# A change to a kernel

A Trainium2 kernel in Tile for eight cores. Each change is traced through the code before it is run; then its result is given, and at the end why.

## The inputs

From the reference program:

~~~python
D_MODEL = 2048
BATCH = 1
SEQ = 256
DEPTH = 2
CHUNK = 64
D_MIX = D_MODEL
SSD_HEAD_DIM = 64
SSD_INNER = D_MIX // 2
SSD_HEADS = SSD_INNER // SSD_HEAD_DIM
SSD_GROUPS = 2
SSD_STATE = 128
SSD_CONV = 4
ATT_HEAD_DIM = 64
ATT_HEADS = (D_MIX // 4) // ATT_HEAD_DIM
ATT_KV_HEADS = 2
WINDOW = 128
WIN_CHUNKS = WINDOW // CHUNK
POOL_DIM = D_MIX // 4
POOL_WINDOWS = (2, 4, 8, 16)
POOL_GROUPS = len(POOL_WINDOWS)
POOL_GROUP_DIM = POOL_DIM // POOL_GROUPS
D_FF = 5632
FFN_CONV = 3
EPS = 1e-6
Z_COLS = SSD_INNER
XBC_COLS = SSD_INNER + 2 * SSD_GROUPS * SSD_STATE
DT_COLS = SSD_HEADS
Q_COLS = ATT_HEADS * ATT_HEAD_DIM
KV_COLS = ATT_KV_HEADS * ATT_HEAD_DIM
IN_COLS = Z_COLS + XBC_COLS + DT_COLS + Q_COLS + 2 * KV_COLS + POOL_DIM
MIX_OUT = SSD_INNER + Q_COLS + POOL_DIM
kernel_name = "hybrid_ssd_swa_pool_sandwich"
_drawn_inputs = setup_float32
def setup_float32(seed: int = 0) -> dict:
    key = jax.random.key(0)
    ks = jax.random.split(key, 24)
    f32 = jnp.float32
    nrm = lambda k, shape, sc: jax.random.normal(k, shape, f32) * sc
    dt0 = jnp.exp(jax.random.uniform(ks[5], (DEPTH, SSD_HEADS), f32, np.log(1e-3), np.log(1e-1)))
    return {
        "x": jax.random.normal(ks[0], (BATCH, SEQ, D_MODEL), f32),
        "norm_mix_pre": 1.0 + nrm(ks[1], (DEPTH, D_MODEL), 0.05),
        "w_in": nrm(ks[2], (DEPTH, D_MODEL, IN_COLS), D_MODEL ** -0.5),
        "conv_w": nrm(ks[3], (DEPTH, SSD_CONV, XBC_COLS), SSD_CONV ** -0.5),
        "conv_b": nrm(ks[4], (DEPTH, XBC_COLS), 0.01),
        "dt_bias": dt0 + jnp.log(-jnp.expm1(-dt0)),
        "a_log": jnp.log(jax.random.uniform(ks[6], (DEPTH, SSD_HEADS), f32, 1.0, 16.0)),
        "d_skip": 1.0 + nrm(ks[7], (DEPTH, SSD_HEADS), 0.1),
        "ssd_norm": 1.0 + nrm(ks[8], (DEPTH, SSD_INNER), 0.05),
        "attn_sinks": nrm(ks[9], (DEPTH, ATT_HEADS), 1.0),
        "pool_w": nrm(ks[10], (DEPTH, POOL_GROUPS, POOL_GROUP_DIM, POOL_GROUP_DIM), POOL_GROUP_DIM ** -0.5),
        "pool_scale": 1.0 + nrm(ks[11], (DEPTH, POOL_DIM), 0.1),
        "w_out": nrm(ks[12], (DEPTH, MIX_OUT, D_MODEL), MIX_OUT ** -0.5),
        "norm_mix_post": 1.0 + nrm(ks[13], (DEPTH, D_MODEL), 0.05),
        "norm_ffn_pre": 1.0 + nrm(ks[14], (DEPTH, D_MODEL), 0.05),
        "ffn_up": nrm(ks[15], (DEPTH, D_MODEL, 2 * D_FF), D_MODEL ** -0.5),
        "ffn_conv_w": nrm(ks[16], (DEPTH, FFN_CONV, 2 * D_FF), FFN_CONV ** -0.5),
        "ffn_conv_b": nrm(ks[17], (DEPTH, 2 * D_FF), 0.01),
        "ffn_down": nrm(ks[18], (DEPTH, D_FF, D_MODEL), D_FF ** -0.5),
        "norm_ffn_post": 1.0 + nrm(ks[19], (DEPTH, D_MODEL), 0.05),
    }
def setup_float32(seed=0):
    import zlib
    import numpy as np
    out = dict(_drawn_inputs(seed))
    spreads = {}
    factors = {'conv_b': 4.257, 'attn_sinks': 4.812, 'ffn_conv_b': 4.865}
    for name, (base, spread) in spreads.items():
        noise = np.random.default_rng([zlib.crc32(name.encode()), seed]).standard_normal(out[name].shape)
        drawn = base * np.exp(spread * noise) if base else spread * noise
        out[name] = __import__('jax').numpy.asarray(drawn.astype(out[name].dtype))
    for name, factor in factors.items():
        out[name] = (out[name] * factor).astype(out[name].dtype)
    return out
def setup_inputs():
    return {k: jnp.asarray(v).astype(jnp.bfloat16) for k, v in setup_float32(0).items()}
~~~

## The kernel

This version passes the check below.

~~~python
import numpy as np
import ml_dtypes
import concourse.bass as bass
from concourse import mybir
BF = mybir.dt.bfloat16
F32 = mybir.dt.float32
I32 = mybir.dt.int32
ALU = mybir.AluOpType
ACTF = mybir.ActivationFunctionType
AX = mybir.AxisListType
NC8 = 8
KT = 16
HT = 128
OT = 16
NEG = -1.0e30
EPS = 1e-6
ALL8 = ("core_a", "core_b", "hbm")
def input_shard_spec():
    return {
        "ffn_down": (None, ALL8, None),
        "dt_bias": (None, ALL8),
        "a_log": (None, ALL8),
        "d_skip": (None, ALL8),
        "attn_sinks": (None, ALL8),
        "ssd_norm": (None, ALL8),
        "pool_scale": (None, ALL8),
        "pool_w": (None, ("core_a", "core_b"), None, "hbm"),
    }
def _tables():
    p = np.arange(128)
    ident = np.eye(128, dtype=np.float32)
    tri = (p[:, None] <= p[None, :]).astype(np.float32)
    negm = np.where(p[:, None] <= p[None, :], 0.0, NEG).astype(np.float32)
    cb = np.concatenate([ident, tri, negm], axis=1).astype(ml_dtypes.bfloat16)
    pf = np.zeros((8, 128, 384 + 128), np.float32)
    pb = np.zeros((8, 128, 384), np.float32)
    for c in range(8):
        slope = 2.0 ** (-8.0 * (c + 1) / 8.0)
        for T in range(2):
            q = 128 * T + p[:, None]
            k = np.arange(128 * (T + 1))[None, :]
            dist = np.abs(q - k)
            dc = q // 64 - k // 64
            ok = (dc == 0) | (dc == 1)
            b = np.where(ok, -slope * dist, NEG)
            if T == 0:
                pf[c, :, 0:128] = b
            else:
                pf[c, :, 128:384] = b
        r = np.arange(8)
        pf[c, 0:8, 384:512] = (r // 4 == c // 4)[:, None].astype(np.float32)
        win = (2, 4, 8, 16)[c // 2]
        s = np.arange(256)[:, None]
        t = np.arange(256)[None, :]
        cnt = np.minimum(t + 1, win)
        P = np.where((s <= t) & (s > t - win), 1.0 / cnt, 0.0) - (s == t)
        pb[c, :, 0:128] = P[0:128, 0:128]
        pb[c, :, 128:256] = P[0:128, 128:256]
        pb[c, :, 256:384] = P[128:256, 128:256]
    return cb, np.concatenate([pf.astype(ml_dtypes.bfloat16), pb.astype(ml_dtypes.bfloat16)], axis=2)
def kernel(tc, ins, outs):
    nc = tc.nc
    cb_np, pc_np = _tables()
    cb_d = nc.inline_tensor(cb_np, name="cbd")
    pc_d = nc.inline_tensor(pc_np, name="pcd")
    pid = nc.sync.partition_id()
    pidg = nc.gpsimd.partition_id()
    pida = nc.scalar.partition_id()
    ga = nc.s_assert_within(pida >> 2, 0, 1, skip_runtime_bounds_check_because="partition_id is below 8")
    gg = nc.s_assert_within(pidg >> 2, 0, 1, skip_runtime_bounds_check_because="partition_id is below 8")
    gs = nc.s_assert_within(pid >> 2, 0, 1, skip_runtime_bounds_check_because="partition_id is below 8")
    gh = nc.s_assert_within(pid >> 1, 0, 3, skip_runtime_bounds_check_because="partition_id is below 8")
    V, S, G = nc.vector, nc.scalar, nc.gpsimd
    class Ordered:
        def matmul(self, *a, **k):
            return tc.keep_in_program_order(nc.tensor.matmul(*a, **k))
        def transpose(self, *a, **k):
            return tc.keep_in_program_order(nc.tensor.transpose(*a, **k))
    T_ = Ordered()
    from contextlib import ExitStack
    es = ExitStack()
    with es:
        cpool = es.enter_context(tc.sbuf_pool(name="const", bufs=1))
        wpool = es.enter_context(tc.sbuf_pool(name="wts", bufs=1))
        xp = es.enter_context(tc.sbuf_pool(name="xchg", bufs=1))
        sp = es.enter_context(tc.sbuf_pool(name="work", bufs=2))
        st = es.enter_context(tc.sbuf_pool(name="stat", bufs=2))
        pmm = es.enter_context(tc.psum_pool(name="pmm", bufs=4))
        psm = es.enter_context(tc.psum_pool(name="psm", bufs=4))
        def mm_tile(dt=F32, shape=(128, 512)):
            return pmm.tile(list(shape), dt, name="mm", tag="mm")
        def sm_tile(dt=F32, shape=(128, 512)):
            return psm.tile(list(shape), dt, name="sm", tag="sm")
        rA = [xp.tile([128, 8, KT * OT], BF, name=f"rA{h}") for h in range(2)]
        rG = [xp.tile([128, 8, KT, OT], BF, name=f"rG{h}") for h in range(2)]
        rS = [xp.tile([8, HT], F32, name=f"rS{h}") for h in range(2)]
        hC = [xp.tile([128, KT, HT], BF, name=f"hC{h}") for h in range(2)]
        cc = es.enter_context(tc.collective(
            replica_groups=[list(range(8))],
            shared_outs=[t[:] for t in rA + rG + rS + hC], sems=20))
        S.preload_act_table_set("natural_log_exp_and_others")
        xt = [sp.tile([128, 2048], BF, name=f"xt{h}", tag="send") for h in range(2)]
        xo = sp.tile([2 * OT, 2048], BF, name="xo", tag="so")
        cb = cpool.tile([128, 384], BF, name="cb")
        trif = cpool.tile([128, 128], F32, name="trif")
        identf = cpool.tile([128, 128], F32, name="identf")
        onesf = cpool.tile([128, 128], F32, name="onesf")
        onesb = cpool.tile([128, 128], BF, name="onesb")
        pk = cpool.tile([128, 896], BF, name="pk")
        maskf = cpool.tile([8, 128], F32, name="maskf")
        pf, pb = pk[:, 0:512], pk[:, 512:896]
        rN = cpool.tile([128, 128], BF, name="rN")
        r2 = cpool.tile([64, 128], BF, name="r2")
        rF = sp.tile([8, 1408], BF, name="rF", tag="so")
        srow = cpool.tile([1, 16], BF, name="srow")
        identb, trib, negm = (cb[:, i * 128:(i + 1) * 128] for i in range(3))
        V.memset(onesb[:], 1.0)
        V.memset(onesf[:], 1.0)
        V.memset(r2[32:34, :], 0.0)
        epst = cpool.tile([128, 1], F32, name="epst")
        V.memset(epst[:], EPS)
        nc.sync.dma_start(xt[0][:], ins["x"][0, 0:HT, :])
        DA, DG = nc.scalar.dma_start, G.dma_start
        DA(cb[:], cb_d[:])
        norms = ("norm_mix_pre", "norm_mix_post", "norm_ffn_pre", "norm_ffn_post")
        cw = ins["conv_w"].rearrange("l t c -> (l t) c")
        offs_a = (pida * 128, ga * 128 + 1024, ga * 128 + 1280)
        offs_g = (pidg * 128, gg * 128 + 1024, gg * 128 + 1280)
        def nrow(D, i):
            D(rN[32 * i:32 * i + 32, :], ins[norms[i]].rearrange("l (k p) -> (l k) p", p=128))
        nrow(DA, 0)
        for j in range(3):
            DA(r2[8 * j:8 * j + 8, :], cw[:, bass.ds(offs_a[j], 128)])
        for j in range(3):
            DG(r2[24 + 2 * j:26 + 2 * j, :], ins["conv_b"][:, bass.ds(offs_g[j], 128)])
        for i in range(1, 4):
            nrow(DG, i)
        DG(r2[30:32, :], ins["ssd_norm"][:, :])
        DG(r2[32:34, 64:128], ins["pool_scale"][:, :])
        for i, (nm, n) in enumerate((("dt_bias", 4), ("a_log", 4), ("d_skip", 4), ("attn_sinks", 2))):
            DG(srow[0:1, 4 * i:4 * i + n], ins[nm].rearrange("l h -> (l h)").unsqueeze(0))
        DG(pk[:], pc_d[bass.ds(pidg, 1), :, :].rearrange("o p f -> (o p) f"))
        for h in range(2):
            DG(xo[OT * h:OT * h + OT, :], ins["x"][0, bass.ds(pidg * OT + h * HT, OT), :])
        FFC = ((0, 0, 704), (704, 5632 + 640, 64), (768, 5632, 640))
        fw = ins["ffn_conv_w"].rearrange("l t c -> (l t) c")
        for d0, s0, n in FFC:
            DG(rF[0:6, d0:d0 + n], fw[:, bass.ds(pidg * 704 + s0, n)])
            DG(rF[6:8, d0:d0 + n], ins["ffn_conv_b"][:, bass.ds(pidg * 704 + s0, n)])
        Wl = []
        bulk = []
        def wdma(dst, src, depth):
            i = nc.sync.dma_start(dst, src)
            if depth and len(bulk) >= depth:
                tc.add_manual_dep(i.ins, bulk[-depth], mybir.DependencyInfo(
                    mybir.DependencyClass.Sync, mybir.DependencyReason.DATA), reason="bulk load depth")
            bulk.append(i.ins.name)
        def load_in(l):
            W = {}
            Wl.append(W)
            win = ins["w_in"][l, :, :].rearrange("(k p) c -> p k c", p=128)
            dep = 3 if l else 0
            def col(name, off, n, dst=None, c0=0, parts=4):
                t = dst if dst is not None else wpool.tile([128, KT, n], BF, name=f"w_{name}", tag=f"w_{name}")
                st_ = KT // parts
                for i in range(parts):
                    wdma(t[:, i * st_:(i + 1) * st_, c0:c0 + n], win[:, i * st_:(i + 1) * st_, bass.ds(off, n)], dep)
                return t
            g = gs
            W["x"] = col("x", pid * 128 + 1024, 128)
            if l == 0:
                nc.sync.dma_start(xt[1][:], ins["x"][0, HT:2 * HT, :])
            vud = wpool.tile([128, KT, 194], BF, name="w_vud", tag="w_vud")
            W["B"] = col("B", g * 128 + 2048, 128)
            col("dt", pid * 2 + 2560, 2, dst=vud, c0=192, parts=1)
            W["C"] = col("C", g * 128 + 2304, 128)
            col("v", g * 64 + 3216, 64, dst=vud, c0=0, parts=2)
            col("u", gh * 128 + 3344, 128, dst=vud, c0=64)
            W["vud"] = vud
            W["z"] = col("z", pid * 128, 128)
            qk = wpool.tile([128, KT, 128], BF, name="w_qk", tag="w_qk")
            col("q", pid * 64 + 2576, 64, dst=qk, c0=0, parts=2)
            col("k", g * 64 + 3088, 64, dst=qk, c0=64, parts=2)
            W["qk"] = qk
            pw = wpool.tile([128, 64], BF, name="w_pw", tag="w_pw")
            wdma(pw[:], ins["pool_w"][l, 0, :, :], dep)
            W["pw"] = pw
        def load_o(l):
            W, dep = Wl[l], 3 if l else 4
            wo = [wpool.tile([128, 2048], BF, name=f"w_o{i}", tag=f"w_o{i}") for i in range(2)]
            for i in range(2):
                c = slice(1024 * i, 1024 * i + 1024)
                wdma(wo[1][0:64, c], ins["w_out"][l, bass.ds(pid * 64 + 1024, 64), c], dep)
                wdma(wo[1][64:128, c], ins["w_out"][l, bass.ds(pid * 64 + 1536, 64), c], dep)
            for i in range(2):
                c = slice(1024 * i, 1024 * i + 1024)
                wdma(wo[0][:, c], ins["w_out"][l, bass.ds(pid * 128, 128), c], dep)
            W["o"] = wo
        def load_up(l):
            W, dep = Wl[l], 3 if l else 4
            up = ins["ffn_up"][l, :, :].rearrange("(k p) c -> p k c", p=128)
            u0 = wpool.tile([128, KT, 512], BF, name="w_ua", tag="w_ua")
            u1 = wpool.tile([128, KT, 896], BF, name="w_ub", tag="w_ub")
            for k in range(0, KT, 4):
                for gv in range(2):
                    wdma(u0[:, k:k + 4, 256 * gv:256 * gv + 256], up[:, k:k + 4, bass.ds(pid * 704 + 5632 * gv, 256)], dep)
            for k in range(0, KT, 2):
                wdma(u1[:, k:k + 2, 0:448], up[:, k:k + 2, bass.ds(pid * 704 + 256, 448)], dep)
                if k % 8 == 0:
                    wdma(u1[:, k:k + 8, 448:512], up[:, k:k + 8, bass.ds(pid * 704 + (5632 + 640), 64)], dep)
                wdma(u1[:, k:k + 2, 512:896], up[:, k:k + 2, bass.ds(pid * 704 + (5632 + 256), 384)], dep)
            W["up"] = {}
            for j in range(2):
                W["up"][j], W["up"][6 + j] = (u0, 128 * j), (u0, 256 + 128 * j)
            for j in range(2, 6):
                W["up"][j] = (u1, 128 * (j - 2))
            for j in range(8, 11):
                W["up"][j] = (u1, 512 + 128 * (j - 8))
        def load_dn(l):
            W, dep = Wl[l], 3 if l else 4
            dns = []
            for k in range(6):
                n = 128 if k < 5 else 64
                t = wpool.tile([128, 2048], BF, name=f"w_dn{k}", tag=f"w_dn{k}") if k < 5 else dn5
                for i in range(2):
                    c = slice(1024 * i, 1024 * i + 1024)
                    wdma(t[0:n, c], ins["ffn_down"][l, 128 * k:128 * k + n, c], dep)
                dns.append(t)
            W["dn"] = dns
        dn5 = cpool.tile([128, 2048], BF, name="dn5")
        V.memset(dn5[64:128, :], 0.0)
        act5 = [cpool.tile([128, HT], BF, name=f"act5_{h}") for h in range(2)]
        for h in range(2):
            V.memset(act5[h][64:128, :], 0.0)
        load_in(0)
        load_o(0)
        load_up(0)
        load_dn(0)
        pcN = cpool.tile([128, 128], F32, name="pcN")
        pc2 = cpool.tile([128, 34], F32, name="pc2")
        pcF = cpool.tile([128, 11, 8], F32, name="pcF")
        scf = cpool.tile([128, 16], F32, name="scf")
        nega = cpool.tile([128, 4], F32, name="nega")
        dg = [cpool.tile([128, 12, 128], BF, name=f"diag{l}") for l in range(2)]
        def gcol(nm, l):
            return pcN[:, nm * 32 + l * 16:nm * 32 + l * 16 + 16]
        def make_diag(l):
            for j in range(3):
                for t in range(4):
                    c = 8 * j + 4 * l + t
                    V.tensor_scalar(dg[l][:, 4 * j + t, :], identb, pc2[:, c:c + 1], None, op0=ALU.mult)
        ps = sm_tile(BF, (128, 32))
        T_.transpose(ps[:], rN[0:32, :], identb[0:32, 0:32])
        V.tensor_copy(pcN[:, 0:32], ps[:])
        def params_mix():
            V.tensor_copy(trif[:], trib)
            ps = sm_tile(BF, (128, 34))
            T_.transpose(ps[:], r2[0:34, :], identb[0:34, 0:34])
            V.tensor_copy(pc2[:], ps[:])
            make_diag(0)
            ps = sm_tile(F32, (128, 16))
            T_.matmul(ps[:, 0:14], onesb[0:1, :], srow[0:1, 0:14], start=True, stop=True)
            for hd in range(2):
                T_.matmul(ps[64 * hd:64 * hd + 64, 14:16], onesb[0:1, 0:64],
                          srow[0:1, 8 + hd:12:2], start=True, stop=True)
            V.tensor_copy(scf[:], ps[:])
            S.activation(nega[:], scf[:, 4:8], ACTF.Exp)
        def params_rest():
            tc.keep_in_program_order(V.tensor_copy(maskf[:], pf[0:8, 384:512]))
            ps = sm_tile(BF, (128, 128))
            T_.transpose(ps[:], rN[:], identb)
            V.tensor_copy(pcN[:, 32:128], ps[:, 32:128])
            ps = sm_tile(BF, (128, 11, 8))
            for j in range(11):
                T_.transpose(ps[:, j, :], rF[:, 128 * j:128 * j + 128], identb[0:8, 0:8])
            V.tensor_copy(pcF[:], ps[:])
            make_diag(1)
            ps = sm_tile(BF, (128, KT, 2 * OT))
            for k in range(KT):
                T_.transpose(ps[:, k, :], xo[:, k * 128:(k + 1) * 128], identb[0:2 * OT, 0:2 * OT])
            for h in range(2):
                V.tensor_copy(xres[h][:], ps[:, :, OT * h:OT * h + OT])
        xres = [cpool.tile([128, KT, OT], F32, name=f"xres{h}") for h in range(2)]
        raw = [cpool.tile([128, 3 + 256], BF, name=f"raw{j}") for j in range(3)]
        for j in range(3):
            V.memset(raw[j][:, 0:3], 0.0)
        xbc = [cpool.tile([128, 3, HT], BF, name=f"xbc{h}") for h in range(2)]
        kT = cpool.tile([64, 256], BF, name="kT")
        vu = [cpool.tile([128, 192], BF, name=f"vu{h}") for h in range(2)]
        xdt = [cpool.tile([128, 2, 64], BF, name=f"xdt{h}") for h in range(2)]
        la = [cpool.tile([128, 2], F32, name=f"la{h}") for h in range(2)]
        laB = [cpool.tile([128, 2, 128], F32, name=f"laB{h}") for h in range(2)]
        ncum = [cpool.tile([128, 2], F32, name=f"ncum{h}") for h in range(2)]
        halo = cpool.tile([128, 11, 2], F32, name="halo")
        def rsqrt(ss, shape, scale, name):
            y = st.tile(list(shape), F32, name=f"y_{name}", tag=f"y_{name}")
            S.activation(y[:], ss, ACTF.Ln, scale=scale, bias=epst[0:shape[0], :])
            S.activation(y[:], y[:], ACTF.Exp, scale=-0.5)
            return y
        def bk(ap):
            return ap.unsqueeze(2).to_broadcast([128, KT, OT])
        def bt(ap):
            return ap.unsqueeze(1).to_broadcast([128, KT, OT])
        def col_sum(sq):
            ps = sm_tile(F32, (128, OT))
            for k in range(KT):
                T_.matmul(ps[:], onesb[:], sq[:, k, :], start=(k == 0), stop=(k == KT - 1))
            return ps
        nsem = [0]
        def next_sem():
            s = cc.sems[nsem[0]]
            nsem[0] += 1
            return s
        def a2a(h, src):
            s = next_sem()
            inc = cc.remote_dma_broadcast_einops(rA[h][:], src[:], remote_sem=s, rearrange="R p S f -> S p R f")
            cc.wait_inc(s, inc, acquire=[rA[h][:]])
        def ag(h, src):
            s = next_sem()
            inc = cc.remote_dma_broadcast_einops(rG[h][:], src[:], remote_sem=s, repeat="R p k t -> S p R k t")
            cc.wait_inc(s, inc, acquire=[rG[h][:]])
        def sigmoid(x, shape):
            sg = sp.tile(list(shape), F32, name="sg", tag=f"sg{shape[1]}")
            x_ = x if len(x.shape) == 3 else x.unsqueeze(1)
            S.activation(sg[:], x_, ACTF.Exp, scale=-1.0)
            S.activation(sg[:], sg[:], ACTF.Ln, bias=1.0)
            S.activation(sg[:], sg[:], ACTF.Exp, scale=-1.0)
            return sg
        def mixer(l, h):
            W = Wl[l]
            c0, c1 = HT * h, HT * (h + 1)
            nk = HT * (h + 1)
            sink = scf[:, 12 + l:13 + l]
            def proj(w):
                ps = mm_tile(F32, (128, HT))
                for k in range(KT):
                    if l:
                        T_.matmul(ps[:].rearrange("p (r t) -> p r t", r=8), w[:, k, :], rG[h][:, :, k, :],
                                  start=(k == 0), stop=(k == KT - 1))
                    else:
                        T_.matmul(ps[:], w[:, k, :], hC[h][:, k, :], start=(k == 0), stop=(k == KT - 1))
                return ps
            def ev(o, i_):
                if l == 0:
                    V.tensor_tensor(o, i_, rrow[h][:], op=ALU.mult)
                else:
                    S.activation(o, i_, ACTF.Copy)
            for j, nm in enumerate(("x", "B", "C")):
                ps = proj(W[nm])
                if l and j == 0:
                    for i in range(2):
                        V.tensor_copy(hC[h][:, 8 * i:8 * i + 8, :].rearrange("p k (r t) -> p k r t", r=8),
                                      rG[h][:, :, 8 * i:8 * i + 8, :].rearrange("p r k t -> p k r t"))
                if l == 0 and j == 0:
                    pre2(h)
                ev(raw[j][:, 3 + c0:3 + c1], ps[:])
                if l == 0 and h == 0 and j == 0:
                    params_mix()
                if l == 0 and h == 1 and j == 2:
                    params_rest()
                yield 1.05, 0.0, True, (11.0, 16.0, 20.5)[j] if l == 0 else 0.0
            psv = mm_tile(F32, (128, 194))
            for k in range(KT):
                T_.matmul(psv[:], hC[h][:, k, :], W["vud"][:, k, :], start=(k == 0), stop=(k == KT - 1))
            xb = st.tile([128, 2], F32, name="xb", tag="xb")
            if l == 0:
                V.scalar_tensor_tensor(xb[:], psv[:, 192:194], rcol[h][:], scf[:, 0:2], op0=ALU.mult, op1=ALU.add)
            else:
                V.tensor_tensor(xb[:], psv[:, 192:194], scf[:, 2 * l:2 * l + 2], op=ALU.add)
            ab = st.tile([128, 2], F32, name="ab", tag="ab")
            V.scalar_tensor_tensor(ab[:], xb[:], -1.0, xb[:], op0=ALU.mult, op1=ALU.min)
            e = st.tile([128, 2], F32, name="e", tag="e")
            S.activation(e[:], ab[:], ACTF.Exp)
            S.activation(e[:], e[:], ACTF.Ln, bias=1.0)
            dtv = st.tile([128, 2], F32, name="dtv", tag="dtv")
            V.scalar_tensor_tensor(dtv[:], xb[:], 0.0, e[:], op0=ALU.max, op1=ALU.add)
            V.scalar_tensor_tensor(la[h][:], dtv[:], -1.0, nega[:, 2 * l:2 * l + 2], op0=ALU.mult, op1=ALU.mult)
            V.tensor_copy(laB[h][:], la[h][:].unsqueeze(2).to_broadcast([128, 2, 128]))
            S.activation(vu[h][:], psv[:, 0:192], ACTF.Copy, scale=rcol[h][:] if l == 0 else 1.0)
            yield 1.6, 0.0, False
            xb3 = sp.tile([128, 3, HT], F32, name="xb3", tag="xb3")
            for j in range(3):
                ps = sm_tile(F32, (128, HT))
                for t in range(4):
                    T_.matmul(ps[:], dg[l][:, 4 * j + t, :], raw[j][:, c0 + t:c0 + t + HT], start=(t == 0), stop=(t == 3))
                V.tensor_scalar(xb3[:, j, :], ps[:], pc2[:, 24 + 2 * j + l:25 + 2 * j + l], -40.0, op0=ALU.add, op1=ALU.max)
            sg = sigmoid(xb3[:], (128, 3, HT))
            V.tensor_tensor(xbc[h][:], xb3[:], sg[:], op=ALU.mult)
            xsT, Ct = xbc[h][:, 0, :], xbc[h][:, 2, :]
            yield 0.8, 0.0, True, 23.5 if l == 0 else 0.0
            pz = proj(W["z"])
            zc = sp.tile([128, HT], F32, name="zc", tag="zc")
            if l == 0:
                V.tensor_tensor(zc[:], pz[:], rrow[h][:], op=ALU.mult)
                V.tensor_scalar(zc[:], zc[:], -40.0, None, op0=ALU.max)
            else:
                V.tensor_scalar(zc[:], pz[:], -40.0, None, op0=ALU.max)
            yield 1.05, 0.0, False
            while h and ("ssd", l) not in done:
                yield 0.0, 0.3, False
            pcum = sm_tile(F32, (128, 2))
            if h:
                T_.matmul(pcum[:], onesf[:], la[0][:], start=True, stop=False)
            T_.matmul(pcum[:], trif[:], la[h][:], start=(h == 0), stop=True)
            V.tensor_scalar(ncum[h][:], pcum[:], -1.0, None, op0=ALU.mult)
            prow = sm_tile(F32, (128, 2, 128))
            for hd in range(2):
                if h:
                    T_.matmul(prow[:, hd, :], laB[0][:, hd, :], onesf[:], start=True, stop=False)
                T_.matmul(prow[:, hd, :], laB[h][:, hd, :], trif[:], start=(h == 0), stop=True)
            arg = sp.tile([128, 2, HT], F32, name="arg", tag="arg")
            V.tensor_tensor(arg[:], prow[:], negm.unsqueeze(1).to_broadcast([128, 2, 128]), op=ALU.add)
            decs = []
            for sblk in range(h + 1):
                dec = sp.tile([128, 2, HT], F32, name="dec", tag=f"dec{sblk}")
                src = arg if sblk == h else prow
                for hd in range(2):
                    S.activation(dec[:, hd, :], src[:, hd, :], ACTF.Exp, bias=ncum[sblk][:, hd:hd + 1])
                decs.append(dec)
            pp = sm_tile(F32, (128, HT))
            if h:
                T_.matmul(pp[:], vu[0][:, 64:192], pb[:, 128:256], start=True, stop=False)
                T_.matmul(pp[:], vu[1][:, 64:192], pb[:, 256:384], start=False, stop=True)
            else:
                T_.matmul(pp[:], vu[0][:, 64:192], pb[:, 0:128], start=True, stop=True)
            ppb = sp.tile([128, HT], BF, name="ppb", tag="ppb")
            S.activation(ppb[:], pp[:], ACTF.Copy)
            yield 0.9, 0.0, True, 26.8 if l == 0 else 0.0
            pqk = proj(W["qk"])
            if l == 0 and h == 1:
                load_in(1)
            qT = sp.tile([64, HT], BF, name="qT", tag="qT")
            if l == 0:
                V.tensor_tensor(qT[:], pqk[0:64, :], rrow[h][0:64, :], op=ALU.mult)
                V.tensor_tensor(kT[:, c0:c1], pqk[64:128, :], rrow[h][64:128, :], op=ALU.mult)
            else:
                V.tensor_copy(qT[:], pqk[0:64, :])
                S.activation(kT[:, c0:c1], pqk[64:128, :], ACTF.Copy)
            yield 1.05, 0.0, False
            px = sm_tile(BF, (128, 128))
            T_.transpose(px[:], xsT, identb)
            V.tensor_tensor(xdt[h][:], px[:].rearrange("p (h c) -> p h c", h=2),
                            dtv[:].unsqueeze(2).to_broadcast([128, 2, 64]), op=ALU.mult)
            M = []
            for sblk in range(h + 1):
                pcb = sm_tile(F32, (128, HT))
                T_.matmul(pcb[:], xbc[sblk][:, 1, :], Ct, start=True, stop=True)
                m = sp.tile([128, 2, HT], BF, name=f"M{sblk}", tag=f"M{sblk}")
                V.tensor_tensor(m[:], decs[sblk][:], pcb[:].unsqueeze(1).to_broadcast([128, 2, HT]), op=ALU.mult)
                M.append(m)
            sg = sigmoid(zc[:], (128, 1, HT))
            sz = sp.tile([128, HT], F32, name="sz", tag="sz")
            V.tensor_tensor(sz[:], zc[:], sg[:, 0, :], op=ALU.mult)
            if not h:
                done.add(("ssd", l))
            cat = sp.tile([128, HT], BF, name="cat", tag="cat")
            pS = sm_tile(F32, (128, 256))
            T_.matmul(pS[:, 0:nk], qT[:], kT[:, 0:nk], start=True, stop=True)
            s = sp.tile([128, 256], F32, name="s", tag="s")
            bias = pf[:, 0:128] if h == 0 else pf[:, 128:384]
            V.scalar_tensor_tensor(s[:, 0:nk], pS[:, 0:nk], 0.125, bias, op0=ALU.mult, op1=ALU.add)
            yield 0.4, 0.5, False
            py = sm_tile(F32, (128, HT))
            for hd in range(2):
                for sblk in range(h + 1):
                    T_.matmul(py[64 * hd:64 * hd + 64, :], xdt[sblk][:, hd, :], M[sblk][:, hd, :],
                              start=(sblk == 0), stop=(sblk == h))
            yv = sp.tile([128, HT], F32, name="yv", tag="yv")
            V.scalar_tensor_tensor(yv[:], xsT, scf[:, 14 + l:15 + l], py[:], op0=ALU.mult, op1=ALU.add)
            yg = sp.tile([128, HT], F32, name="yg", tag="yg")
            V.tensor_tensor(yg[:], sz[:], yv[:], op=ALU.mult)
            sq = sp.tile([128, HT], BF, name="sqy", tag="sqy")
            S.activation(sq[:], yg[:], ACTF.Square)
            nm = st.tile([128, 1], F32, name="nm", tag="nm")
            V.tensor_reduce(nm[:], s[:, 0:nk], axis=AX.X, op=ALU.max)
            V.tensor_scalar(nm[:], nm[:], sink, -1.0, op0=ALU.max, op1=ALU.mult)
            den = st.tile([128, 1], F32, name="den", tag="den")
            p = s
            S.activation(p[:, 0:nk], s[:, 0:nk], ACTF.Exp, bias=nm[:], accum_out=den[:])
            es_ = st.tile([128, 1], F32, name="es", tag="es")
            S.activation(es_[:], sink, ACTF.Exp, bias=nm[:])
            pm = sm_tile(F32, (128, HT))
            T_.matmul(pm[64:128, :], W["pw"][:], ppb[:], start=True, stop=True)
            V.tensor_scalar(cat[64:128, :], pm[64:128, :], pc2[64:128, 32 + l:33 + l], None, op0=ALU.mult)
            yield 0.4, 0.8, False
            pss = sm_tile(F32, (1, HT))
            T_.matmul(pss[:], onesb[:, 0:1], sq[:], start=True, stop=True)
            ssr = sp.tile([1, HT], F32, name="ssr", tag="ssr")
            V.tensor_copy(ssr[:], pss[:])
            sem = next_sem()
            inc = cc.remote_dma_broadcast_einops(rS[h][:], ssr[:], remote_sem=sem, repeat="R p f -> S (R p) f")
            cc.wait_inc(sem, inc, acquire=[rS[h][:]])
            V.tensor_tensor(den[:], den[:], es_[:], op=ALU.add)
            V.reciprocal(den[:], den[:])
            pbf = sp.tile([128, 256], BF, name="pbf", tag="pbf")
            V.tensor_scalar(pbf[:, 0:nk], p[:, 0:nk], den[:], None, op0=ALU.mult)
            yield 0.1, 0.6, False
            ppt = sm_tile(BF, (128, 2, HT))
            for b in range(h + 1):
                T_.transpose(ppt[:, b, :], pbf[:, 128 * b:128 * b + 128], identb)
            pT = sp.tile([128, 2, HT], BF, name="pT", tag="pT")
            V.tensor_copy(pT[:, 0:h + 1, :], ppt[:, 0:h + 1, :])
            yield 0.2, 0.4, False
            po = sm_tile(F32, (64, HT))
            for b in range(h + 1):
                T_.matmul(po[:], vu[b][:, 0:64], pT[:, b, :], start=(b == 0), stop=(b == h))
            S.activation(cat[0:64, :], po[:], ACTF.Copy)
            yield 0.1, 0.8, False
            pt = sm_tile(F32, (128, HT))
            T_.matmul(pt[:], maskf[:], rS[h][:], start=True, stop=True)
            r = rsqrt(pt[:], (128, HT), 1.0 / 512, "s")
            yn = sp.tile([128, HT], BF, name="yn", tag="yn")
            V.scalar_tensor_tensor(yn[:], yg[:], pc2[:, 30 + l:31 + l], r[:], op0=ALU.mult, op1=ALU.mult)
            yield 0.2, 1.0, False
            send = sp.tile([128, 8, KT, OT], BF, name="send", tag="send")
            for k4 in range(4):
                ps = mm_tile(F32, (128, 512))
                for i in range(4):
                    k = 4 * k4 + i
                    T_.matmul(ps[:, i * 128:(i + 1) * 128], W["o"][1][:, k * 128:(k + 1) * 128], cat[:], start=True, stop=False)
                    T_.matmul(ps[:, i * 128:(i + 1) * 128], W["o"][0][:, k * 128:(k + 1) * 128], yn[:], start=False, stop=True)
                evac(send, k4, ps)
            a2a(h, send[:].rearrange("p s k t -> p s (k t)"))
            if l == 0 and h == 1:
                load_o(1)
            yield 2.1, 4.2, False
        def evac(send, k4, ps):
            o = send[:, :, 4 * k4:4 * k4 + 4, :].rearrange("p s k t -> p k s t")
            i_ = ps[:].rearrange("p (k s t) -> p k s t", k=4, s=8)
            if k4 == 3:
                V.tensor_copy(o[:, 0:2], i_[:, 0:2])
                S.activation(o[:, 2:4], i_[:, 2:4], ACTF.Copy)
            elif k4 % 2:
                V.tensor_copy(o, i_)
            else:
                S.activation(o, i_, ACTF.Copy)
        def norm_step(l, h, which, last=False):
            gpost = gcol(1 if which == 0 else 3, l)
            pm = sm_tile(F32, (128, KT, OT))
            for r in range(8):
                T_.matmul(pm[:].rearrange("p k t -> p (k t)"), identb, rA[h][:, r, :], start=(r == 0), stop=(r == 7))
            sq = st.tile([128, KT, OT], BF, name="sq", tag="sq")
            S.activation(sq[:], pm[:], ACTF.Square)
            mg = sp.tile([128, KT, OT], F32, name="mg", tag="mg")
            V.tensor_tensor(mg[:], pm[:], bk(gpost), op=ALU.mult)
            yield 1.3, 0.6, False
            ps = col_sum(sq)
            r1 = rsqrt(ps[:], (128, OT), 1.0 / 2048, "c")
            V.tensor_tensor(mg[:], mg[:], bt(r1[:]), op=ALU.mult)
            if last:
                xf = sp.tile([128, KT * OT], BF, name="hs", tag="hs")
                for q in range(2):
                    V.tensor_tensor(xf[:, 128 * q:128 * q + 128].rearrange("p (t k) -> p t k", t=OT),
                                    xres[h][:, q::2, :].rearrange("p k t -> p t k"),
                                    mg[:, q::2, :].rearrange("p k t -> p t k"), op=ALU.add)
                xfin[h] = xf
                yield 0.5, 1.6, False
                return
            V.tensor_tensor(xres[h][:], xres[h][:], mg[:], op=ALU.add)
            gpre = gcol(2, l) if which == 0 else gcol(0, l + 1)
            sq = st.tile([128, KT, OT], BF, name="sq", tag="sq")
            S.activation(sq[:], xres[h][:], ACTF.Square)
            xg = sp.tile([128, KT, OT], F32, name="mg", tag="mg")
            V.tensor_tensor(xg[:], xres[h][:], bk(gpre), op=ALU.mult)
            yield 0.5, 2.0, False
            ps = col_sum(sq)
            r2 = rsqrt(ps[:], (128, OT), 1.0 / 2048, "c")
            hs = sp.tile([128, KT, OT], BF, name="hs", tag="hs")
            V.tensor_tensor(hs[:], xg[:], bt(r2[:]), op=ALU.mult)
            ag(h, hs)
            yield 0.5, 3.8, True
        def ffn(l, h):
            W = Wl[l]
            hT = rG[h]
            def w(t, j):
                return pcF[:, j, 3 * l + t:3 * l + t + 1]
            while h and ("up", l) not in done:
                yield 0.0, 0.3, True
            if h:
                corr = st.tile([128, 11, 2], F32, name="corr", tag="corr")
                ctmp = st.tile([128, 11], F32, name="ctmp", tag="ctmp")
                w0 = pcF[:, :, 3 * l]
                w1 = pcF[:, :, 3 * l + 1]
                V.tensor_tensor(corr[:, :, 0], halo[:, :, 1], w1, op=ALU.mult)
                V.tensor_tensor(ctmp[:], halo[:, :, 0], w0, op=ALU.mult)
                V.tensor_tensor(corr[:, :, 0], corr[:, :, 0], ctmp[:], op=ALU.add)
                V.tensor_tensor(corr[:, :, 1], halo[:, :, 1], w0, op=ALU.mult)
            act = [sp.tile([128, HT], BF, name=f"act{i}", tag=f"act{i}") for i in range(5)] + [act5[h]]
            def tile_conv(j, c):
                wt, o = W["up"][j]
                ps = mm_tile(F32, (128, HT))
                for k in range(KT):
                    T_.matmul(ps[:].rearrange("p (r t) -> p r t", r=8), wt[:, k, o:o + 128],
                              hT[:, :, k, :], start=(k == 0), stop=(k == KT - 1))
                S.activation(c, ps[:], ACTF.Identity, scale=w(2, j), bias=pcF[:, j, 6 + l:7 + l])
                V.scalar_tensor_tensor(c[:, 1:HT], ps[:, 0:HT - 1], w(1, j), c[:, 1:HT], op0=ALU.mult, op1=ALU.add)
                V.scalar_tensor_tensor(c[:, 2:HT], ps[:, 0:HT - 2], w(0, j), c[:, 2:HT], op0=ALU.mult, op1=ALU.add)
                if h:
                    V.tensor_tensor(c[:, 0:2], c[:, 0:2], corr[:, j, :], op=ALU.add)
                else:
                    V.tensor_copy(halo[:, j, :], ps[:, HT - 2:HT])
            for b in range(3):
                cg = sp.tile([128, 2, HT], F32, name="cg", tag="cg")
                cv = sp.tile([128, 2, HT], F32, name="cv", tag="cv")
                for i in range(2):
                    tile_conv(2 * b + i, cg[:, i, :])
                    yield 1.05, 0.0, True
                V.tensor_scalar(cg[:], cg[:], -7.0, None, op0=ALU.max) if b < 2 else [
                    V.tensor_scalar(cg[:, 0, :], cg[:, 0, :], -7.0, None, op0=ALU.max),
                    V.tensor_copy(cv[0:64, 1, :], cg[64:128, 1, :]),
                    V.tensor_scalar(cg[0:64, 1, :], cg[0:64, 1, :], -7.0, None, op0=ALU.max)]
                u = sp.tile([128, 2, HT], F32, name="u", tag="u")
                if b < 2:
                    views = [(cg[:], u[:])]
                else:
                    views = [(cg[:, 0, :], u[:, 0, :]), (cg[0:64, 1, :], u[0:64, 1, :])]
                for x_, u_ in views:
                    S.activation(u_, x_, ACTF.Square)
                    V.tensor_scalar(u_, u_, 0.0713548162726, 1.59576912161, op0=ALU.mult, op1=ALU.add)
                    V.tensor_tensor(u_, u_, x_, op=ALU.mult)
                    S.activation(u_, u_, ACTF.Exp, scale=-1.0)
                    S.activation(u_, u_, ACTF.Ln, bias=1.0)
                    S.activation(u_, u_, ACTF.Exp, scale=-1.0)
                for i in range(2):
                    j = 2 * b + i
                    n = 128
                    if j < 5:
                        tile_conv(6 + j, cv[:, i, :])
                        yield 1.05, 0.0, True
                    else:
                        n = 64
                    V.tensor_tensor(cv[0:n, i, :], cv[0:n, i, :], cg[0:n, i, :], op=ALU.mult)
                    V.tensor_tensor(act[j][0:n, :], cv[0:n, i, :], u[0:n, i, :], op=ALU.mult)
            if l == 0 and h == 1:
                load_up(1)
            if not h:
                done.add(("up", l))
            send = sp.tile([128, 8, KT, OT], BF, name="send", tag="send")
            pss = [mm_tile(F32, (128, 512)) for _ in range(4)]
            for fs in ((0, 1, 2, 3), (4, 5)):
                for k4 in range(4):
                    for i in range(4):
                        k = 4 * k4 + i
                        for f in fs:
                            T_.matmul(pss[k4][:, i * 128:(i + 1) * 128], W["dn"][f][:, k * 128:(k + 1) * 128], act[f][:],
                                      start=(f == 0 and i == 0), stop=(f == 5 and i == 3))
                    if fs[0] == 4:
                        evac(send, k4, pss[k4])
                if fs[0] == 0:
                    yield 4.2, 0.0, False
            a2a(h, send[:].rearrange("p s k t -> p s (k t)"))
            if l == 0 and h == 1:
                load_dn(1)
            yield 2.1, 4.2, False
        def final(h):
            ps = sm_tile(BF, (128, 2, 128))
            for q in range(2):
                T_.transpose(ps[:, q, :], xfin[h][:, 128 * q:128 * q + 128], identb)
            so = sp.tile([128, 256], BF, name="hs", tag="hs")
            V.tensor_copy(so[:], ps[:].rearrange("p q c -> p (q c)"))
            rO = hC[h][:].rearrange("p (r k) t -> p r (k t)", r=8)
            sem = next_sem()
            inc = cc.remote_dma_broadcast_einops(rO, so[:], remote_sem=sem, repeat="R p f -> S p R f")
            cc.wait_inc(sem, inc, acquire=[rO])
            nc.sync.dma_start(outs[0][0, HT * h:HT * (h + 1), :].rearrange("(r t) (k c) -> (t k) r c", r=8, c=256), rO)
        rcol = [cpool.tile([128, 1], F32, name=f"rcol{h}") for h in range(2)]
        rrow = [sp.tile([128, HT], F32, name=f"rrow{h}", tag="cg") for h in range(2)]
        def pre(h):
            yield 0.0, 0.0, False, (0.0, 10.2)[h]
            for k4 in range(4):
                ps = sm_tile(BF, (128, 512))
                for i in range(4):
                    k = 4 * k4 + i
                    T_.transpose(ps[:, i * 128:(i + 1) * 128], xt[h][:, k * 128:(k + 1) * 128], identb)
                for i in range(4):
                    k = 4 * k4 + i
                    o = hC[h][:, k, :]
                    i_ = ps[:, i * 128:(i + 1) * 128]
                    if i % 2:
                        V.tensor_scalar(o, i_, pcN[:, k:k + 1], None, op0=ALU.mult)
                    else:
                        S.activation(o, i_, ACTF.Copy, scale=pcN[:, k:k + 1])
            if not h:
                V.tensor_copy(identf[:], identb)
            ssx = st.tile([128, 1], F32, name="ssx", tag="ssx")
            tc.keep_in_program_order(S.activation(xt[h][:], xt[h][:], ACTF.Square, accum_out=ssx[:]))
            y = rsqrt(ssx[:], (128, 1), 1.0 / 2048, "x")
            V.tensor_copy(rcol[h][:], y[:])
            rBs[h] = sp.tile([128, 128], F32, name="rB", tag="rB")
            V.tensor_copy(rBs[h][:], y[:].to_broadcast([128, 128]))
            yield 1.7, 0.6, True
        def pre2(h):
            ps = sm_tile(F32, (128, HT))
            rB = rBs[h]
            T_.matmul(ps[:], rB[:], identf[:], start=True, stop=True)
            V.tensor_copy(rrow[h][:], ps[:])
        done = set()
        rBs = [None, None]
        xfin = [None, None]
        def half(h):
            yield from pre(h)
            for l in range(2):
                yield from mixer(l, h)
                yield from norm_step(l, h, 0)
                yield from ffn(l, h)
                yield from norm_step(l, h, 1, last=(l == 1))
            final(h)
        gens = [half(0), half(1)]
        ready, bulky, pe = [4.5, 10.2], [False, False], 0.0
        while any(g is not None for g in gens):
            live = [i for i in range(2) if gens[i] is not None]
            i = min(live, key=lambda i: (max(ready[i], pe), bulky[i], i))
            t0 = max(ready[i], pe)
            try:
                cost, lat, nb, *at = next(gens[i])
            except StopIteration:
                gens[i] = None
                continue
            pe = t0 + cost
            ready[i] = max([pe + lat] + at)
            bulky[i] = nb
~~~

## The check

Each version is built for the chip and then run in the instruction-level simulator with its race detector on. The run must end, and the outputs must be finite and agree with the reference within bounds. A version can fail by a data race, a semaphore race, a deadlock, NaN or inf, wrong values, a read of memory that it has not written, or a refusal by the build. The simulator fills memory that was never written with NaN and refuses most reads of bytes that still belong to an earlier tile. Tile gives a tile its slot at its first write; tiles of one tag take their slots in the order in which the code first writes them, while other ready work may be reordered; a deadlock over slots is found when the kernel is built.

## Change 1, to the kernel above

~~~diff
--- before.py
+++ after.py
@@ -258,6 +258,7 @@
             T_.transpose(ps[:], r2[0:34, :], identb[0:34, 0:34])
             V.tensor_copy(pc2[:], ps[:])
             make_diag(0)
+        def params_scal():
             ps = sm_tile(F32, (128, 16))
             T_.matmul(ps[:, 0:14], onesb[0:1, :], srow[0:1, 0:14], start=True, stop=True)
             for hd in range(2):
@@ -352,10 +353,14 @@
                         V.tensor_copy(hC[h][:, 8 * i:8 * i + 8, :].rearrange("p k (r t) -> p k r t", r=8),
                                       rG[h][:, :, 8 * i:8 * i + 8, :].rearrange("p r k t -> p k r t"))
                 if l == 0 and j == 0:
-                    pre2(h)
-                ev(raw[j][:, 3 + c0:3 + c1], ps[:])
-                if l == 0 and h == 0 and j == 0:
-                    params_mix()
+                    ps0 = ps
+                else:
+                    if l == 0 and j == 1:
+                        pre2(h)
+                        ev(raw[0][:, 3 + c0:3 + c1], ps0[:])
+                    ev(raw[j][:, 3 + c0:3 + c1], ps[:])
+                if l == 0 and h == 0 and j:
+                    (params_mix, params_scal)[j - 1]()
                 if l == 0 and h == 1 and j == 2:
                     params_rest()
                 yield 1.05, 0.0, True, (11.0, 16.0, 20.5)[j] if l == 0 else 0.0
@@ -666,7 +671,10 @@
         rcol = [cpool.tile([128, 1], F32, name=f"rcol{h}") for h in range(2)]
         rrow = [sp.tile([128, HT], F32, name=f"rrow{h}", tag="cg") for h in range(2)]
         def pre(h):
-            yield 0.0, 0.0, False, (0.0, 10.2)[h]
+            yield 0.0, 0.0, False, (0.0, 9.8)[h]
+            ssx = st.tile([128, 1], F32, name="ssx", tag="ssx")
+            if h:
+                S.activation(rG[1][:].rearrange("p r k t -> p (r k t)"), xt[h][:], ACTF.Square, accum_out=ssx[:])
             for k4 in range(4):
                 ps = sm_tile(BF, (128, 512))
                 for i in range(4):
@@ -682,8 +690,8 @@
                         S.activation(o, i_, ACTF.Copy, scale=pcN[:, k:k + 1])
             if not h:
                 V.tensor_copy(identf[:], identb)
-            ssx = st.tile([128, 1], F32, name="ssx", tag="ssx")
-            tc.keep_in_program_order(S.activation(xt[h][:], xt[h][:], ACTF.Square, accum_out=ssx[:]))
+            if not h:
+                tc.keep_in_program_order(S.activation(xt[h][:], xt[h][:], ACTF.Square, accum_out=ssx[:]))
             y = rsqrt(ssx[:], (128, 1), 1.0 / 2048, "x")
             V.tensor_copy(rcol[h][:], y[:])
             rBs[h] = sp.tile([128, 128], F32, name="rB", tag="rB")
~~~

### Trace

1. Hunks in order.
 - Hunk 1 splits `params_mix`. The `scf` and `nega` part becomes `params_scal`, which uses one `sm` tile.
 - Hunk 2 holds the j=0 projection as `ps0` (tag `mm`, 4 banks). It moves `pre2(h)` and the write of `raw[0]` to j=1, and moves the two parameter functions to j=1 and j=2 of half 0.
 - Hunk 3 changes the start 10.2 to 9.8, creates `ssx` earlier, and for h=1 squares `xt[1]` into `rG[1]` before the transposes.
 - Hunk 4 keeps the old in-place square for h=0 only.

2. Trace order of the generators, since later steps rest on it. It starts with ready = [4.5, 10.2] and pe = 0.
 - Half 0's first yield leaves pe at 4.5. Its `pre` body costs 1.7, so pe = 6.2 and ready0 = 6.8.
 - Half 0 j=0 starts at 6.8, giving pe = 7.85 and ready0 = 11.0.
 - Half 1's first yield starts at 10.2, and `max([10.2, 9.8])` stays 10.2, so the new constant has no effect here.
 - Half 1's `pre` body gives pe = 11.9 and ready1 = 12.5.
 - Half 0 j=1 (at 11.9) gives pe = 12.95 and ready0 = 16.
 - Half 1 j=0 (12.95) gives pe = 14.0. Half 1 j=1 (14.0) gives pe = 15.05 and ready1 = 16.
 - The tie at 16 goes to half 0 j=2, giving pe = 17.05. Half 1 j=2 follows, giving pe = 18.1. Both halves are then ready at 20.5, and half 0 takes the `psv` stage first.

3. Are `scf` and `nega` traced before their first read? They are written in `params_scal` at half 0 j=2 (t=16). The first readers are the `xb` line and the `la` line of the `psv` stage, at 20.5 for both halves. `sink = scf[:, 12 + l:13 + l]` is only a view. Each producer precedes its reader in the trace, so the tracked dependency exists.

4. Are `pc2`, `dg[0]` and `trif` ready? `params_mix` runs at half 0 j=1. Outside `make_diag`, `pc2` and `dg[0]` are read first by the convolution after `psv`, and `trif` by `pcum` later still. `make_diag(1)` sits in `params_rest` at half 1 j=2, after `params_mix` at 11.9, so its `pc2` exists. The index `(params_mix, params_scal)[j - 1]` gives 0 for j=1 and 1 for j=2; j=0 is excluded by `and j`. No parameter call is lost.

5. Branches of the projection loop.
 - For l=0, j=0: `ps0 = ps`, with no evacuation.
 - For l=0, j=1: `pre2(h)`, then `ev(raw[0]..., ps0[:])`, then `ev(raw[1]..., ps[:])`.
 - For l=0, j=2: only `ev(raw[2]...)`.
 - For l=1: the condition `l == 0 and j == 0` is false, so every j reaches `ev(raw[j]...)`.
 - `ps0` is a local of each generator, so half 1 cannot overwrite half 0's. `pre2` has its own local `ps`, so the caller's `ps` is intact. `ev` reads `rrow[h]`, which is traced just above by `pre2`. All three raw tiles are still filled.

6. Can the held `ps0` exhaust the four `mm` banks? The `mm` tiles in order are: A = h0 j0, B = h0 j1, C = h1 j0, D = h1 j1, E = h0 j2, F = h1 j2.
 - At D at most A, B, C, D are live, which fits.
 - E needs one bank back. A and B are freed by VectorE after `pre2(0)`'s matmul, which lies after B and before C on the ordered TensorE stream. E therefore waits on nothing behind itself.
 - F needs another bank, and B is free by the same route. C and D are freed after `pre2(1)`, behind D and ahead of E.
 - `psv` of half 0 takes a seventh tile, with all of these already evacuable.
 No cycle forms.

7. The `sm` banks: `pre2(0)`'s tile now comes after the four transposes of `pre(1)`. Those are read by `V.tensor_scalar` and `S.activation` into `hC[1]`, which need `pcN[:, 0:32]` and `xt[1]`. Neither depends on `rrow[0]` or `raw[0]`. Does `xt[1]` need anything from TensorE? Its DMA is issued in `load_in(0)` with depth 0 around it, so no. The banks turn over.

8. `rB` has two slots, and `rBs[0]`, `rBs[1]` are its only two tiles. Both can stay live until their `pre2`, even though `pre(1)` is now traced before `pre2(0)` reads `rBs[0]`. `rrow[0]` and `rrow[1]` fill the two `cg` slots in the order h0 (11.9), h1 (14.0). The first later `cg` tile is in `ffn`, after `rrow`'s last readers in each mixer at l=0 are traced? That slot takeover rests on `rrow[0]`'s release, and `rrow[1]`'s last reader (`kT`) needs no tile of half 0's ffn beyond what was so before. The move of first writes changes neither last reader nor slot count.

9. New operand: `rG[1][:].rearrange("p r k t -> p (r k t)")` has 8·16·16 = 2048 bf16 per partition, equal to `xt[1]`'s 2048. The view is contiguous, starts at partition 0, lies in SBUF, and ScalarE may write SBUF. `ssx` is fp32 [128,1] as before. Both `Square` calls write it before `rsqrt` reads it, so no NaN enters. Tag `ssx` has two tiles and two slots, and for h=0 the early `tile()` call takes no slot until the write.

10. Is `xt[1]` read correctly? Before, the square overwrote it after the transposes. Now the square only reads it, so doing it first spoils nothing, and the transposes see raw x. The later `send` tile of that tag waits for both readers. Dropping `keep_in_program_order` for h=1 leaves an ordinary ScalarE op whose only input is a DMA, so its input cannot make it wait on later work.

11. Can the scratch write to `rG[1]` collide with a peer's write there, or destroy gathered data? `rG[1]` is first received at `ag(1, hs)` after layer 0's mixer, and nobody reads it between; l=0 projections read `hC[h]`. A peer issues that broadcast only after `cc.wait_inc` in its `a2a(1)`, which counts all eight senders. This core's send needs `cat` and `yn`, hence `raw`, `rrow[1]`, `rBs[1]`, `y`, `ssx[1]`, and `ssx[1]` comes from the very instruction that writes `rG[1]`. Engine-attached semaphore updates fire on completion, as the Trainium skill's PSUM page states, so the scratch write has finished before any peer can send. The path runs through real waits, not queue order. In addition `acquire=[rG[h][:]]` names the buffer, and `rO` over `hC` likewise receives after local writes. The collective's internal code is not printed, but the data chain alone orders the pair.

12. `remote_dma` semaphores: the count and order of `next_sem()` calls are untouched, because neither `pre` nor the first three projections call it.

13. Values: `rcol[1]` and `rrow[1]` come from the same sum of squares; the discarded squares never reach a reader, since `rG[1]` is fully replaced by the gather (r = 0..7, all k, t) before l=0's `ffn`. The convolution of half 1 reads `raw[j]` columns 128..258, the first three from half 0, which are written at half 0's j=1 and j=2, before it.

14. Weighing: no fault was found. The riskiest new access is the ScalarE write to the shared `rG[1]`; the chain from `accum_out=ssx[:]` through `a2a` and its `wait_inc` closes it. Next comes the longer life of `ps0`, closed by `pre2(0)` lying ahead of the fifth `mm` tile. The forecast is that the version passes.

Verdict before the run: it passes the check (chance of passing: 88 in 100).

### Result

The version passed the check.

## Why change 1 passed

A near version deadlocked:

~~~text
concourse.bass_interp.DeadlockException: Deadlock detected!
Tile junk_306 (needed by I-374, InstActivation from kernel.py::678) is waiting for a slot of tag 'so' of pool 'work' (bufs=2); all of that tag's slots are held by rF_145, xo_135.
Tile w_vud_856 (needed by I-862, InstDMACopy from kernel.py::153) is waiting for a slot of tag 'w_vud' (without tag= or offset=, a tile's tag is its name) of pool 'wts' (bufs=1); all of that tag's slots are held by w_vud_191.
If the tiles on a line above must be live at the same time, raise bufs= for their tag or give some of them another tag.
[cut]
~~~

From that version to this one:

~~~diff
--- before.py
+++ after.py
@@ -669,5 +669,4 @@
             cc.wait_inc(sem, inc, acquire=[rO])
             nc.sync.dma_start(outs[0][0, HT * h:HT * (h + 1), :].rearrange("(r t) (k c) -> (t k) r c", r=8, c=256), rO)
-        junk = sp.tile([128, 2048], BF, name="junk", tag="so")
         rcol = [cpool.tile([128, 1], F32, name=f"rcol{h}") for h in range(2)]
         rrow = [sp.tile([128, HT], F32, name=f"rrow{h}", tag="cg") for h in range(2)]
@@ -676,5 +675,5 @@
             ssx = st.tile([128, 1], F32, name="ssx", tag="ssx")
             if h:
-                S.activation(junk[:], xt[h][:], ACTF.Square, accum_out=ssx[:])
+                S.activation(rG[1][:].rearrange("p r k t -> p (r k t)"), xt[h][:], ACTF.Square, accum_out=ssx[:])
             for k4 in range(4):
                 ps = sm_tile(BF, (128, 512))
~~~

The easiest place to break was the discarded output of half 1's early `Square`. In `pre(1)` it now comes before the transposes, so it cannot overwrite `xt[1]`, and it needs 2048 bf16 elsewhere. `rG[1][:].rearrange("p r k t -> p (r k t)")` supplies 8·16·16 = 2048 in a tile of its own in pool `xchg`, so no slot is awaited.

The near version wrote `junk[:]` under tag `so`. The message says both slots were held by `rF_145` and `xo_135`. Their readers are the transposes in `params_rest`, traced at half 1's j=2. TensorE is kept in program order, and `pre2(1)`'s matmul at j=1 stands ahead of them. That matmul needs `rB`, then `y`, then `ssx`, which the `junk` activation writes. This closes the cycle; the rule comes from the code and the message. The `w_vud_856` line is likely a consequence: layer 1's load waits for layer 0's readers behind the stuck stream.

Borrowing `rG[1]` is safe against peers. A peer's `ag(1, hs)` needs its `rA[1]` reads in `norm_step`, which `acquire=[rA[h][:]]` holds until all eight `a2a` sends landed. This core's send depends on `ssx[1]`, written by the same instruction as the scratch. Reads of `rG[1]` wait through `acquire=[rG[h][:]]`.

On a chip. No chip run of this version is shown, and a pass in the simulator leaves that open.

The trace in hindsight. Step 11 decided it, with step 9 for the operand; its chain is right but one link is misnamed. It says "A peer issues that broadcast only after `cc.wait_inc`". That call executes nothing; the peer's `norm_step` matmuls on `rA[1]` wait, and `hs` depends on them. Step 7 says "the four transposes of `pre(1)`": there are 4·4 = 16, in four `sm` tiles. Step 3 puts the `psv` stage "at 20.5 for both halves": only half 0's is traced at 20.5. It leaves pe at 22.1 with `bulky` false, so half 0's convolution comes next and half 1's `psv` stage is traced at 22.9; `params_scal` still comes before both. Step 8 leans on "what was so before" for the `cg` slots; the pass settles that doubt, as it does the held `ps0` of step 6. The clock values of step 2 and the column range of step 13 recount correctly. No step asked which pool tag could have held the scratch, the point the near version failed on.

To carry over. When an instruction's discarded output moves to another buffer earlier in the trace, check whether that buffer's tag slots are held by tiles whose readers follow, on an ordered engine, something that needs the instruction's result. If it borrows a peer-written buffer instead, trace the data chain from the scratch write to the peer's send.
